# A change to a kernel

A Trainium2 kernel in raw Bass. Each change is traced through the code before it is run; then its result is given, and at the end why.

## The inputs

From the reference program:

~~~python
D_MODEL = 1024
BATCH = 1
SEQ = 512
DEPTH = 2
HEAD_DIM = 64
SB_HEADS = 8
SB_WIDTH = SB_HEADS * HEAD_DIM
SB_BLOCK = 128
LRU_WIDTH = 512
LRU_BLOCKS = 8
LRU_BLOCK_DIM = LRU_WIDTH // LRU_BLOCKS
LRU_C = 8.0
CONV_WIDTH = 4
AB_IN_WIDTH = 3 * SB_WIDTH + 2 * LRU_WIDTH
AB_MIX_WIDTH = SB_WIDTH + LRU_WIDTH
SWA_HEADS = 16
SWA_KV_HEADS = 4
SWA_GROUP = SWA_HEADS // SWA_KV_HEADS
SWA_WINDOW = 128
C_IN_WIDTH = (SWA_HEADS + 2 * SWA_KV_HEADS) * HEAD_DIM
C_MIX_WIDTH = SWA_HEADS * HEAD_DIM
ROPE_THETA = 10000.0
N_EXPERTS = 16
N_GROUPS = 4
GROUP_SIZE = N_EXPERTS // N_GROUPS
TOP_K = 2
D_FF = 512
PLE_DIM = 256
N_EVEN = (DEPTH + 1) // 2
N_ODD = DEPTH // 2
DEEPNORM_ALPHA = (2 * DEPTH) ** 0.25
DEEPNORM_BETA = (8 * DEPTH) ** -0.25
LN_EPS = 1e-5
kernel_name = "hybrid_sb_lru_swa_grouped_moe_deepnorm"
~~~

The reference program's inputs, by name, type and shape:

~~~text
x: float32 [1, 512, 1024]
p: float32 [2, 1, 512, 256]
positions: int32 [1, 512]
w_in_ab: float32 [1, 1024, 2560]
w_out_ab: float32 [1, 1024, 1024]
conv_w: float32 [1, 4, 512]
conv_b: float32 [1, 512]
lru_w_r: float32 [1, 8, 64, 64]
lru_b_r: float32 [1, 512]
lru_w_i: float32 [1, 8, 64, 64]
lru_b_i: float32 [1, 512]
lru_lambda: float32 [1, 512]
w_qkv_c: float32 [1, 1024, 1536]
w_out_c: float32 [1, 1024, 1024]
sinks_c: float32 [1, 16]
ln_mix_g: float32 [2, 1024]
ln_mix_b: float32 [2, 1024]
ln_ffn_g: float32 [2, 1024]
ln_ffn_b: float32 [2, 1024]
w_router: float32 [1024, 16]
b_router: float32 [16]
exp_w_gate: float32 [2, 16, 1024, 512]
exp_w_up: float32 [2, 16, 1024, 512]
exp_w_down: float32 [2, 16, 512, 1024]
ple_w_proj: float32 [2, 256, 1024]
ple_w_gate: float32 [2, 1024, 1024]
ple_b_gate: float32 [2, 1024]
~~~

## The kernel

This version passes the check below. Parts that the changes do not touch are left out, as marked.

~~~python
import concourse.bass as bass
from concourse import mybir
from contextlib import ExitStack
F32 = mybir.dt.float32
F32R = mybir.dt.float32r
BF16 = mybir.dt.bfloat16
I32 = mybir.dt.int32
ALU = mybir.AluOpType
ACT = mybir.ActivationFunctionType
AX = mybir.AxisListType
P = 128
D = 1024
S = 512
DEPTH = 2
NT = S // P
DC = D // P
# ... lines 17 to 19 left out
LRU = 512
LC = LRU // P
SWA_H, SWA_KV = 16, 4
GRP = SWA_H // SWA_KV
NE, NG, GS = 16, 4, 4
# ... lines 25 to 27 left out
ALPHA = (2 * DEPTH) ** 0.25
EPS = 1e-5
NEG = -1e30
SLOTS = 6
SLOT_W = DC * 512
# ... lines 33 to 46 left out
def trunk(nc, x, p, positions, w_in_ab, w_out_ab, conv_w, conv_b, lru_w_r, lru_b_r, lru_w_i,
# ... lines 48 to 50 left out
    with ExitStack() as ctx:
# ... lines 52 to 59 left out
        rounded = [nc.alloc_sbuf_tensor_at(f"rounded{k}", [P, DC, 512], F32R, offset=ring_at + k * SLOT_W * 4) for k in range(SLOTS)]
        x_high = nc.alloc_sbuf_tensor_at("x_high", [P, DC, S], F32R, offset=nc.sbuf_base - DC * S * 4)
        vec_mix = sb("vec_mix", [P, 2, D])
        w_bd = sb("w_bd", [P, 2, LC, P])
# ... lines 64 to 73 left out
        lru_p = sb("lru_p", [P, 8, LC])
        conv_p = sb("conv_p", [P, 4, LC])
        slots_bf = sb("slots_bf", [P, P], BF16)
        stri_bf = sb("stri_bf", [P, P], BF16)
        ones_bf = sb("ones_bf", [P, P], BF16)
        tok_id = sb("tok_id", [P, NT, 2], BF16)
# ... lines 80 to 91 left out
        bank = [ctx.enter_context(nc.psum_tensor(f"bank{i}", [P, 512], F32)) for i in range(8)]
        x_dram = [nc.dram_tensor(f"x_rows{i}", [S, D], F32).ap() for i in range(DEPTH)]
        y_dram = [[nc.dram_tensor(f"y_rows{i}_{w}", [NE * P, D], F32).ap() for w in range(WINDOWS)] for i in range(DEPTH)]
        def wk(at, n):
            return work[:, at:at + n]
# ... lines 97 to 100 left out
        def ple_raw(n):
            return slot(L_PLE[DEPTH - 1] + n).rearrange("p (c n) -> p c n", c=DC)
        def ring_times(n):
            return n // SLOTS + (n % SLOTS == 5)
        def proj_bank(n):
            return 2 + n % 4 if n < 16 else (5, 6, 7, 1)[n - 16]
        def slot(n):
            s = n % SLOTS
            return ring[:, s * SLOT_W:(s + 1) * SLOT_W]
        qT = wk(0, 2048).rearrange("p (c s) -> p c s", c=4)
        kT = wk(2048, 2048).rearrange("p (c s) -> p c s", c=4)
        v0 = wk(4096, 2048).rearrange("p (t n) -> p t n", t=NT)
        gr = wk(6144, 2048).rearrange("p (c s) -> p c s", c=LC)
        xr = wk(8192, 2048).rearrange("p (c s) -> p c s", c=LC)
        xc = wk(10240, 2048).rearrange("p (c s) -> p c s", c=LC)
        gi = wk(12288, 2048).rearrange("p (c s) -> p c s", c=LC)
        r_t = wk(14336, 512)
        r_d = wk(14848, 512)
        rows = work[0:36, 0:P]
        pos_row = work[32:36, P:2 * P].bitcast(I32)
        slot_i = wk(14336, P).bitcast(I32)
        turns_i = wk(14848, P).bitcast(I32).rearrange("p (t f) -> p t f", t=NT)
        zb = [wk(8192 + SEGW * i, SEGW) for i in range(3)]
        tb = [wk(12032 + SEGW * i, SEGW) for i in range(2)]
        raw = [wk(1280 * i, 1280) for i in range(2)]
        rope_a, rope_b = wk(2560, 1280), wk(3840, 1280)
        rot = [wk(5120 + 1536 * i, 1536) for i in range(2)]
        qT1 = wk(8192, 4096).rearrange("p (c s) -> p c s", c=8)
        kT1 = wk(12288, 2048).rearrange("p (c s) -> p c s", c=4)
        v1 = wk(14336, 1024).rearrange("p (t n) -> p t n", t=NT)
        sc = [wk(at, 1024).rearrange("p (h s) -> p h s", h=GRP) for at in (0, 1024, 6144)]
        pT1 = [wk(2048 + 1024 * i, 1024).rearrange("p (j n) -> p j n", j=2) for i in range(2)]
        y_sw = [wk(4096 + 1024 * i, 1024) for i in range(2)]
        vec_ffn = wk(0, 2048).rearrange("p (k n) -> p k n", k=2)
        b_ple = wk(2048, 1024)
        p_tok = wk(3072, 1024).rearrange("p (t n) -> p t n", t=NT)
        pT = wk(4096, 1024).rearrange("p (c s) -> p c s", c=2)
        xe = [wk(5120 + 1024 * i, 1024) for i in range(2)]
        xeT = [wk(7168 + 1024 * i, 1024).rearrange("p (c s) -> p c s", c=DC) for i in range(2)]
        hh = [wk(9216 + 512 * i, 512) for i in range(2)]
# ... lines 141 to 147 stand in the diff
        rsel = route[:, 0:64].rearrange("p (t e) -> p t e", t=NT)
        rwin = route[:, 64:96].bitcast(BF16).rearrange("p (t e) -> p t e", t=NT)
        wgt = route[:, 128:136].rearrange("p (k t) -> p k t", k=2)
        s_x = [sem(f"x_loaded{t}") for t in range(NT)]
        s_w0 = sem("first_weights_loaded")
        in_full = [sem(f"in_weights_loaded{k}") for k in range(5)]
        s_whi = sem("weights_high_ready")
        s_wlo = sem("weights_low_ready")
        s_xlo = sem("x_low_ready")
        s_small = sem("small_loaded")
        s_bd = sem("gates_loaded")
        s_vmix = sem("ln_mix_loaded")
        s_vffn = sem("ln_ffn_loaded")
        s_p = sem("p_loaded")
        s_posn = sem("positions_loaded")
        s_posf = sem("positions_cast")
        ring_full = [sem(f"ring_full{i}") for i in range(SLOTS)]
        s_ident = sem("ident_made")
        s_pool = sem("pool_step")
        s_const = sem("consts_made")
        s_dve = sem("dve_step")
        s_act = sem("act_step")
        tr_full = sem("transposed")
        tr_out = sem("transposed_copied")
        proj_full = sem("proj_summed")
        proj_out = sem("proj_copied")
        s_lrup = sem("lru_params_ready")
        s_conv = sem("conv_ready")
        gate_full = sem("lru_gates_summed")
        gate_out = sem("lru_gates_read")
        s_T = sem("lru_tanh_ready")
        s_u2 = sem("lru_u2_ready")
        s_sq = sem("lru_root_ready")
        s_lru = sem("lru_ready")
        z_full = sem("z_summed")
        z_out = sem("z_copied")
# ... lines 184 to 249 left out
        ov = {(i, w): [sem(f"ov_{n}_{i}_{w}") for n in ("enter", "loaded", "step", "written", "dve", "y_gathered", "x_gathered")]
              for i in range(DEPTH) for w in range(1, WINDOWS)}
# ... lines 252 to 272 left out
        def _(sp):
# ... lines 274 to 277 left out
            def last_use(n):
                for i in range(DEPTH):
# ... lines 280 to 338 left out
            for i in range(DEPTH):
# ... lines 340 to 352 left out
        def _(pe):
            mm, tr = nc.tensor.matmul, nc.tensor.transpose
# ... lines 355 to 382 left out
            def z_scores(h):
                r, c = HD * (h % 2), h // 2
                wait(pe, z_out, h)
                for kt in (0, 1, 3, 2):
                    o = SEG[kt]
                    b, o = bank[2 + o // 512], o % 512
                    last = mm(b[:, o:o + S - kt * P], kT[r:r + HD, c, kt * P:(kt + 1) * P], qT[r:r + HD, c, kt * P:S],
                              start=True, stop=True)
                last.then_inc(z_full, 1)
            for n in range(20):
                kind, j = n // 4, n % 4
                if n == 16:
                    pe.wait_ge(proj_out, 16)
                    pe.wait_ge(gate_out, 2 * LC)
# ... lines 397 to 399 left out
                pe.wait_ge(s_wlo, n + 1 if kind < 4 else 20)
# ... lines 401 to 403 left out
                hi, lo, cols = rounded[3 + kind % 2], rounded[kind % 3], slice(j * P, (j + 1) * P)
                xh, xl = x_high, rounded[5]
                for c in range(DC):
                    for k, (w, x_) in enumerate(((hi, xh), (hi, xl), (lo, xh))):
                        at_ = dict(start=c == 0 and k == 0, stop=c == DC - 1 and k == 2)
                        if kind < 4:
                            last = mm(o[:, :], w[:, c, cols], x_[:, c, :], **at_)
                        else:
                            last = mm(o[:, :], x_[:, c, cols], w[:, c, :], **at_)
                last.then_inc(proj_full, 1)
                if n in (7, 9, 11, 13):
                    c = (n - 7) // 2
                    if c == 0:
                        pe.wait_ge(s_bd, 16 * 7)
                        pe.wait_ge(s_const, 3)
                    pe.wait_ge(s_conv, c + 1)
                    for k in range(2):
                        wait(pe, gate_out, 2 * c - 1 + k)
                        mm(bank[6 + k][:, :], w_bd[:, k, c, :], xc[:, c, :], start=True, stop=True).then_inc(gate_full, 1)
            def after_sums(h):
# ... lines 424 to 426 left out
                for kt in (0, 1, 3, 2):
                    b, o = bank[5 + SEG[kt] // 512], SEG[kt] % 512
                    for k2 in range(kt, NT):
                        width = S - k2 * P
                        last = mm(b[:, o + (k2 - kt) * P:o + (k2 - kt) * P + width],
# ... lines 432 to 434 left out
            def weigh(h):
# ... lines 436 to 438 left out
                for kt in range(NT):
                    last = mm(bank[h % 2][:, kt * P:S], v0[:, kt, pair:pair + 2 * HD], zb[h % 3][:, SEG[kt]:SEG[kt] + S - kt * P],
                              start=kt == 0, stop=kt == NT - 1)
                last.then_inc(y_full, 1)
            def lru_part(K):
                t, n = divmod(K, 2)
                w = weights(L_OUT[0] + n)
                for c in range(LC):
                    mm(bank[2 + K][:, :], gr[:, c, t * P:(t + 1) * P], w[:, LC + c, :], start=c == 0, stop=False)
# ... lines 448 to 459 left out
                        lru_part(2)
                    weigh(h - 1)
            pe.wait_ge(y_out, SBH)
            def out_proj(i, t):
                for n in range(2):
                    K = 8 * i + 2 * t + n
                    w = weights(L_OUT[i] + n)
                    wait(pe, op_out, K - 3)
                    begun = i == 0 and K < 3
                    chunks = (list(range(DC)) if i == 1 else list(range(LC)) if begun else list(range(LC, DC)) + list(range(LC)))
                    for c in chunks:
                        src = gr[:, c - LC, :] if i == 0 and c >= LC else xT[:, c, :]
                        last = mm(bank[2 + K % 4][:, :], src[:, t * P:(t + 1) * P], w[:, c, :],
                                  start=c == chunks[0] and not begun, stop=c == chunks[-1])
                    last.then_inc(op_full, 1)
            def turn_normed(i, kind, t):
                pe.wait_ge(s_xln, 4 * (2 * i + kind) + t + 1)
                if i == DEPTH - 1 and kind == 1:
                    pe.wait_ge(s_xlo, 2 * NT + 2 * t)
                turn_x(t)
            def logits(i, t):
                for c in range(DC):
                    last = mm(bank[6][:, t * NE:(t + 1) * NE], xT[:, c, t * P:(t + 1) * P], w_rt[:, c, :],
                              start=c == 0, stop=c == DC - 1)
                if t == NT - 1:
                    last.then_inc(lg_full, 1)
            def out_and_turn(i):
                for t in range(NT + 2):
                    if t < NT:
                        out_proj(i, t)
                    if t >= 2:
                        xT_ready()
                        logits(i, t - 2)
                    if 1 <= t <= NT:
                        turn_normed(i, 0, t - 1)
            def table_sums(done, ready, value):
# ... lines 496 to 502 stand in the diff
                for b in range(2):
                    turn4(lambda k: p_tok[:, 2 * b + k % 2, (k // 2) * P:(k // 2 + 1) * P])
                pe.wait_ge(s_mask, i + 1)
                pe.wait_ge(tr_out, n_tr[0])
                for t in range(NT):
                    for t2 in range(t + 1):
                        mm(bank[7][:, t * NE:(t + 1) * NE], (stri_bf if t2 == t else ones_bf)[:, :], mask_bf[:, t2, :],
                           start=t2 == 0, stop=t2 == t)
                for t in range(NT):
                    last = mm(bank[7][:, NT * NE:(NT + 1) * NE], ones_bf[:, :], mask_bf[:, t, :], start=t == 0, stop=t == NT - 1)
                last.then_inc(rk_full, 1)
                table_sums(id_full, s_onehot, i + 1)
            def experts(i):
                N0 = NE * i
                L = L_MOE[i]
                def turn_xe(half, par, E):
                    b = bank[1 - half]
                    for k in range(4):
                        last = tr(b[:, k * P:(k + 1) * P], xe[par][:, 4 * half + k::DC], ident[:, :])
                    last.then_inc((xa_full, xb_full)[half], 1)
                def gate_up(par, E, n, j):
                    pe.wait_ge(xa_out, E + 1)
                    pe.wait_ge(xb_out, E + 1)
                    wait(pe, s_h, E - 1)
                    for k in range(2):
                        w = weights(n + k, j)
                        for c in range(DC):
                            last = mm(bank[2 + 2 * par + k][:, :], xeT[par][:, c, :], w[:, c, :], start=c == 0, stop=c == DC - 1)
                        last.then_inc((g_full, u_full)[k], 1)
                def turn_hidden(par, E):
                    pe.wait_ge(s_h, E + 1)
                    for k in range(FC):
                        last = tr(bank[0][:, k * P:(k + 1) * P], hh[par][:, k::FC], ident[:, :])
                    last.then_inc(ht_full, 1)
                def down(par, E, n, j, half):
                    if half == 0:
# ... lines 539 to 542 left out
                    for c in range(FC):
                        last = mm(bank[6 + half][:, :], hT[par][:, c * P:(c + 1) * P], w[:, c, half * 512:(half + 1) * 512],
# ... lines 545 to 575 left out
            def window(i, w):
# ... lines 577 to 579 left out
                with pe.Fori(0, NE) as e:
# ... lines 581 to 589 left out
                    for k in range(2):
                        for c in range(DC):
                            last = mm(bank[2 + k][:, :], xeT[0][:, c, :], slot(own + k)[:, c * 512:(c + 1) * 512], start=c == 0, stop=c == DC - 1)
# ... lines 593 to 598 left out
                    for k in range(2):
                        for c in range(FC):
                            last = mm(bank[6 + k][:, :], hT[0][:, c * P:(c + 1) * P], slot(own + 2)[:, c * D + k * 512:c * D + (k + 1) * 512],
# ... lines 602 to 604 left out
            def ple_and_turn(i):
                def gate(t, n):
# ... lines 607 to 610 left out
                    if i == DEPTH - 1:
                        pe.wait_ge(s_wlo, 20 + n + 1)
                        pe.wait_ge(s_xlo, 2 * NT + 2 * t + 2)
                        products = ((x_high, rounded[n]), (x_high, rounded[3 + n]), (rounded[2], rounded[n]))
                    else:
                        products = ((xT, w),)
                    for c in range(DC):
                        for k, (x_, w_) in enumerate(products):
                            last = mm(bank[2 + K % 4][:, :], x_[:, c, ts], w_[:, c, :], start=c == 0 and k == 0,
# ... lines 620 to 624 left out
                def embed(t, n):
# ... lines 626 to 628 left out
                    for c in range(2):
                        last = mm(bank[6 + n][:, :], pT[:, c, t * P:(t + 1) * P], w[:, c, n * 512:(n + 1) * 512],
# ... lines 631 to 637 left out
                for t in range(NT + 1):
# ... lines 639 to 646 left out
                    if i + 1 < DEPTH and t >= 1:
                        pe.wait_ge(s_px, 8 * i + 2 * t)
                        turn_x(t - 1)
            def qkv():
                xT_ready()
                for t in range(NT + 1):
                    if t < NT:
                        for n in range(3):
# ... lines 655 to 657 left out
                            for c in range(DC):
                                last = mm(bank[2 + K % 6][:, :], xT[:, c, t * P:(t + 1) * P], w[:, c, :], start=c == 0, stop=c == DC - 1)
# ... lines 660 to 664 left out
            def scores(u):
# ... lines 666 to 668 left out
                for g in (0, 2, 1, 3):
# ... lines 670 to 672 left out
                    last = mm(o, qT1[r:r + HD, h // 2, b * P:(b + 1) * P], kT1[r:r + HD, kv, lo:(b + 1) * P], start=True, stop=True)
                last.then_inc(sc_full, 1)
            def swa():
# ... lines 676 to 685 left out
                def weigh_v(u):
# ... lines 687 to 692 left out
                    for g in range(GRP):
                        for j in js:
                            last = mm(bank[6 + u % 2][:, g * HD:(g + 1) * HD], pT1[u % 2][:, j, g * P:(g + 1) * P],
# ... lines 696 to 715 left out
            for i in range(DEPTH):
# ... lines 717 to 728 left out
        def _(act):
# ... lines 730 to 744 left out
            for k, v in enumerate((conv_b, lru_b_r, lru_b_i, lru_lambda)):
                act.dma_start(rows[LC * k:LC * k + LC, :], v[0].rearrange("(c p) -> c p", p=P)).then_inc(s_small, 16)
# ... lines 747 to 749 left out
            act.wait_ge(s_const, 1)
            for k, w in enumerate((lru_w_r, lru_w_i)):
                for h in range(2):
                    act.dma_start(w_bd[h * HD:(h + 1) * HD, k, :, h * HD:(h + 1) * HD],
# ... lines 754 to 764 left out
            def high(n):
# ... lines 766 to 773 left out
                A(rounded[3 + k % 2][:, :, b], w_raw(k)[:, :, b], ACT.Copy).then_inc(s_whi, 1)
# ... lines 775 to 792 left out
            for n in range(20):
# ... lines 794 to 798 left out
                if n == 16:
                    act.wait_ge(s_u2, LC)
# ... lines 801 to 809 left out
                if n in (8, 10, 12, 14):
# ... lines 811 to 813 left out
                    act.wait_ge(gate_full, 2 * c + 1)
                    wait(act, s_u2, c)
                    A(r_t, bank[6][:, :], ACT.Tanh, scale=0.5, bias=lru_p[:, 1, c:c + 1]).then_inc(gate_out, 1)
                    act.wait_ge(gate_full, 2 * c + 2)
# ... lines 818 to 831 left out
            def moe_loads(i):
# ... lines 833 to 837 left out
                if i + 1 < DEPTH:
# ... lines 839 to 916 left out
            def ple(i):
# ... lines 918 to 920 left out
                def after(t):
                    if i + 1 < DEPTH:
# ... lines 923 to 927 left out
                if i == DEPTH - 1:
                    to = x_high
                    for n in range(2):
                        act.wait_ge(ring_full[(L_PLE[i] + n) % SLOTS], 16 * ring_times(L_PLE[i] + n))
                        A(rounded[n][:, :, :], ple_raw(n), ACT.Copy).then_inc(s_whi, 1)
# ... lines 933 to 982 left out
            for i in range(DEPTH):
# ... lines 984 to 994 left out
        def _(dve):
# ... lines 996 to 1003 left out
            def x_low(g):
# ... lines 1005 to 1007 left out
                V.tensor_tensor(rounded[5][at_], bank[(g + 1) % 2][:, :].rearrange("p (c s) -> p c s", c=4), x_high[at_].bitcast(F32),
                                ALU.subtract).then_inc(s_xlo, 1)
            def low(n):
                k, b = n // 4, slice(n % 4 * P, (n % 4 + 1) * P)
                dve.wait_ge(s_whi, n + 1)
                V.tensor_tensor(rounded[k % 3][:, :, b], w_raw(k)[:, :, b], rounded[3 + k % 2][:, :, b].bitcast(F32), ALU.subtract).then_inc(s_wlo, 1)
# ... lines 1014 to 1021 left out
            dve.wait_ge(s_const, 2)
            pos_f, frq = route[:, 0:4], band[:, 0:32]
            ang = route[:, 64:192].rearrange("p (t f) -> p t f", t=NT)
            link(V.tensor_tensor(ang, pos_f.unsqueeze(2).to_broadcast([P, NT, 32]),
                                 frq.unsqueeze(1).to_broadcast([P, NT, 32]), ALU.mult))
# ... lines 1027 to 1056 left out
            def decay(c):
# ... lines 1058 to 1063 left out
                V.scalar_tensor_tensor(gi[:, c, :], r_t, 2.0, r_t, ALU.subtract, ALU.mult).then_inc(s_u2, 1)
            for n in range(16):
                for m in split_at(n):
                    low(m)
                if 1 <= n < 1 + LC:
# ... lines 1069 to 1073 left out
            for c in range(LC):
# ... lines 1075 to 1089 left out
                last.then_inc(s_arg, 1)
            def y_copy(h):
                dve.wait_ge(y_full, h + 1)
                r = HD * (h % 2)
                V.tensor_copy(xT[r:r + HD, h // 2, :], bank[h % 2][r:r + HD, :]).then_inc(y_out, 1)
            softplus(0)
            for h in range(SBH + 1):
                if h + 1 < SBH:
                    softplus(h + 1)
                if h < SBH:
                    argument(h)
                if h >= 1:
                    y_copy(h - 1)
            def ln_stats(i, kind, t):
                for k in range(2):
                    last = V.bn_stats(st[:, t, k, :], x_tok[:, t, k * 512:(k + 1) * 512])
                link(last)
                link(V.bn_aggr(mv[:, t, :], st[:, t, :, :]))
                V.tensor_scalar(lnp[:, t, 0:1], mv[:, t, 1:2], EPS, None, ALU.add).then_inc(s_ve, 1)
            def ln_scale(i, kind, t, g, b):
                K = 4 * (2 * i + kind) + t + 1
                V.scalar_tensor_tensor(x_tok[:, t, :], x_tok[:, t, :], mv[:, t, 0:1], g, ALU.subtract, ALU.mult).then_inc(s_xc, 1)
                dve.wait_ge(s_xc, K)
                dve.wait_ge(s_rstd, K)
                V.scalar_tensor_tensor(x_tok[:, t, :], x_tok[:, t, :], lnp[:, t, 1:2], b, ALU.mult, ALU.add).then_inc(s_xln, 1)
            def add_and_norm(i):
                dve.wait_ge(s_vmix, 32 * (i + 1))
                for t in range(NT):
                    for n in range(2):
                        K = 8 * i + 2 * t + n
                        dve.wait_ge(op_full, K + 1)
                        xs = x_tok[:, t, n * 512:(n + 1) * 512]
                        last = V.scalar_tensor_tensor(xs, xs, ALPHA, bank[2 + K % 4][:, :], ALU.mult, ALU.add).then_inc(op_out, 1)
                    dve.wait_ge(op_out, 8 * i + 2 * t + 2)
                    ln_stats(i, 0, t)
                    ln_scale(i, 0, t, vec_mix[:, 0, :], vec_mix[:, 1, :])
# ... lines 1126 to 1133 stand in the diff
                link(V.tensor_copy(route[:, 192:224], bank[4][:, 0:2 * NE]))
                two = route[:, 192:224].rearrange("p (e k) -> p e k", k=2)
                return V.tensor_tensor(idx_i[:, :], two[:, :, 0], two[:, :, 1], ALU.add)
            def router(i):
                off = [14336 + 64]
                def tmp(n):
                    off[0] += n
                    return work[:, off[0] - n:off[0]]
                pr = r_probs
                te = pr.rearrange("p (t e) -> p t e", t=NT)
                gx = pr.rearrange("p (g x) -> p g x", x=GS)
                t1, c1, oh1, oh2, pr2, rk = (tmp(64) for _ in range(6))
                v3 = lambda a: a.rearrange("p (g x) -> p g x", x=GS)
                t3 = lambda a: a.rearrange("p (t e) -> p t e", t=NT)
                g1, g2, mk, gsum, geq, ohg, m1, m2 = (tmp(16) for _ in range(8))
                gm, p1, p2, den = (tmp(4) for _ in range(4))
                over = lambda a, n: a.unsqueeze(2).to_broadcast([P, a.shape[1], n])
                key = key4[:, :].unsqueeze(1).to_broadcast([P, NT * NG, GS])
                key_g = key4[:, :].unsqueeze(1).to_broadcast([P, NT, NG])
                def first_max(src3, mx, oh3, t3_, c3, mk_, n, key_):
                    link(V.tensor_reduce(mx, src3, AX.X, ALU.max))
                    link(V.tensor_tensor(t3_, src3, over(mx, n), ALU.is_equal))
                    link(V.tensor_tensor(c3, t3_, key_, ALU.mult))
                    link(V.tensor_reduce(mk_, c3, AX.X, ALU.max))
                    link(V.tensor_tensor(oh3, c3, over(mk_, n), ALU.is_equal))
                dve.wait_ge(lg_full, i + 1)
                link(V.tensor_tensor(te, bank[6][:, 0:NT * NE].rearrange("p (t e) -> p t e", t=NT),
                                     b_rt[:, :].unsqueeze(1).to_broadcast([P, NT, NE]), ALU.add))
                link(V.tensor_reduce(gm, te, AX.X, ALU.max))
                V.tensor_tensor(te, te, over(gm, NE), ALU.subtract).then_inc(s_lg, 1)
                dve.wait_ge(s_ex, i + 1)
                link(V.tensor_reduce(den, te, AX.X, ALU.add))
                link(V.reciprocal(den, den))
                link(V.tensor_tensor(te, te, over(den, NE), ALU.mult))
                first_max(gx, g1, v3(oh1), v3(t1), v3(c1), mk, GS, key)
                link(V.scalar_tensor_tensor(pr2, oh1, -4.0, pr, ALU.mult, ALU.add))
                first_max(v3(pr2), g2, v3(oh2), v3(t1), v3(c1), mk, GS, key)
                link(V.tensor_tensor(gsum, g1, g2, ALU.add))
                first_max(v3(gsum), gm, v3(ohg), v3(geq), v3(m1), p1, NG, key_g)
                V.tensor_tensor(v3(oh1), v3(oh1), over(ohg, GS), ALU.mult)
                V.tensor_tensor(m1, g1, ohg, ALU.mult)
                link(V.tensor_tensor(v3(oh2), v3(oh2), over(ohg, GS), ALU.mult))
                V.tensor_tensor(m2, g2, ohg, ALU.mult)
                V.tensor_tensor(mask_bf[:, :, :], t3(oh1), t3(oh2), ALU.add).then_inc(s_mask, 1)
                link(V.tensor_tensor(c1, oh1, oh2, ALU.add))
# ... lines 1179 to 1184 stand in the diff
                link(V.tensor_copy(rk, bank[7][:, 0:64]))
                link(V.tensor_reduce(p1, v3(m1), AX.X, ALU.add))
                link(V.tensor_reduce(p2, v3(m2), AX.X, ALU.add))
                link(V.tensor_tensor(den, p1, p2, ALU.add))
                link(V.reciprocal(den, den))
                V.tensor_tensor(wgt[:, 0, :], p1, den, ALU.mult)
                link(V.tensor_tensor(wgt[:, 1, :], p2, den, ALU.mult))
                link(V.tensor_reduce(m1[:, 0:1], bank[7][:, 64:80], AX.X, ALU.max))
                V.tensor_copy(most_i[:, :], m1[:, 0:1]).then_inc(s_most, 1)
                link(V.tensor_tensor(t3(t1), t3(rk), e_base[:, :].unsqueeze(1).to_broadcast([P, NT, NE]), ALU.add))
                for w in range(1, WINDOWS):
                    link(V.tensor_scalar(pr2, rk, float(w * P), float((NE - 1) * P), ALU.is_ge, ALU.mult))
                    link(V.tensor_tensor(t1, t1, pr2, ALU.add))
                for k, oh in enumerate((oh1, oh2)):
                    link(V.tensor_tensor(pr2, t1, oh, ALU.mult))
                    link(V.tensor_reduce(p1, t3(pr2), AX.X, ALU.add))
                    link(V.tensor_copy(pos_i[:, 0, k, :], p1))
                    for w in range(1, WINDOWS):
                        link(V.tensor_scalar(p1, p1, float(-NE * P), None, ALU.add))
                        link(V.tensor_scalar(p2, p1, 0.0, float(8 * NE * P), ALU.is_lt, ALU.mult))
                        link(V.tensor_tensor(pos_i[:, w, k, :], p1, p2, ALU.add))
            def experts(i):
                N0 = NE * i
                def hT_copy(par, E):
                    dve.wait_ge(ht_full, E + 1)
                    V.tensor_copy(hT[par], bank[0][:, :]).then_inc(ht_out, 1)
                def hidden(par, E):
                    dve.wait_ge(s_th, E + 1)
                    V.scalar_tensor_tensor(th[par], th[par], 1.0, bank[2 + 2 * par][:, :], ALU.add, ALU.mult).then_inc(s_hg, 1)
                    dve.wait_ge(s_hg, E + 1)
                    dve.wait_ge(u_full, E + 1)
                    V.scalar_tensor_tensor(hh[par], th[par], 0.5, bank[3 + 2 * par][:, :], ALU.mult, ALU.mult).then_inc(s_h, 1)
                hidden(0, N0)
                with dve.Fori(0, NE // 2 - 1) as j:
                    hT_copy(0, 2 * j + N0)
                    hidden(1, 2 * j + (N0 + 1))
# ... lines 1221 to 1233 left out
                one_hots(w, link_1).then_inc(step, 1)
                dve.wait_ge(step, 2)
                table(link_2).then_inc(step, 1)
                with dve.Fori(0, NE) as e:
                    def before(name):
                        dve.wait_ge(step, e * OV + (at[name] - 1))
                    before("silu")
                    V.scalar_tensor_tensor(th[0], th[0], 1.0, bank[2][:, :], ALU.add, ALU.mult).then_inc(step, 1)
                    before("h")
                    V.scalar_tensor_tensor(hh[0], th[0], 0.5, bank[3][:, :], ALU.mult, ALU.mult).then_inc(step, 1)
                    before("hT_out")
                    V.tensor_copy(hT[0], bank[0][:, :]).then_inc(step, 1)
                dve.wait_ge(step, OV * NE + OV_ROUTE)
            def combine_and_ple(i):
                dve.wait_ge(s_vffn, 48 * (i + 1))
                def combine(t):
                    y = yg[t % 2]
                    dve.wait_ge(s_xa, NT * i + t + 1)
                    dve.wait_ge(s_yg[t % 2], 32 * (2 * i + t // 2 + 1))
                    link(V.scalar_tensor_tensor(x_tok[:, t, :], y[:, 0, :], wgt[:, 0, t:t + 1], x_tok[:, t, :], ALU.mult, ALU.add))
                    V.scalar_tensor_tensor(x_tok[:, t, :], y[:, 1, :], wgt[:, 1, t:t + 1], x_tok[:, t, :], ALU.mult, ALU.add).then_inc(s_comb, 1)
                    dve.wait_ge(s_comb, NT * i + t + 1)
                    ln_stats(i, 1, t)
                    ln_scale(i, 1, t, vec_ffn[:, 0, :], vec_ffn[:, 1, :])
                def biased(t, n):
                    K = 8 * i + 2 * t + n
                    dve.wait_ge(pg_full, K + 1)
                    wait(dve, s_px, K - 1)
                    V.tensor_tensor(gt[n], bank[2 + K % 4][:, :], b_ple[:, n * 512:(n + 1) * 512], ALU.add).then_inc(s_pg, 1)
                def gated(t, n):
                    K = 8 * i + 2 * t + n
                    dve.wait_ge(s_pt, K + 1)
                    V.scalar_tensor_tensor(gt[n], gt[n], 1.0, bank[6 + n][:, :], ALU.add, ALU.mult).then_inc(s_pp, 1)
                    dve.wait_ge(s_pp, K + 1)
                    xs = x_tok[:, t, n * 512:(n + 1) * 512]
                    return V.scalar_tensor_tensor(xs, gt[n], 0.5, xs, ALU.mult, ALU.add).then_inc(s_px, 1)
# ... lines 1270 to 1275 stand in the diff
                        for a in range(2):
                            g = TR_PLE + 2 * t + a
                            at_ = (slice(None), slice(4 * a, 4 * a + 4), slice(t * P, (t + 1) * P))
# ... lines 1279 to 1289 stand in the diff
                    biased(t, 1)
                    gated(t, 0)
                    gated(t, 1)
                    if t + 2 < NT:
                        combine(t + 2)
                        tile_low(t + 2)
            def qkv():
                dve.wait_ge(s_rope, 3)
                for t in range(NT):
                    r = raw[t % 2]
                    dve.wait_ge(qkv_out, 3 * t + 3)
                    if t >= 2:
                        dve.wait_ge(tr_full, TR_QKV + 3 * (t - 1))
                    link(V.tensor_tensor(rope_a.rearrange("p (h f) -> p h f", f=32), r.rearrange("p (h f) -> p h f", f=32),
                                         cos_t[:, t, :].unsqueeze(1).to_broadcast([P, 40, 32]), ALU.mult))
                    dve.wait_ge(s_ropeb, t + 1)
                    V.tensor_tensor(rot[t % 2][:, 0:1024], rope_a[:, 0:1024], rope_b[:, 0:1024], ALU.add)
                    kd = rot[t % 2][:, 1024:1536].rearrange("p (k two d) -> p k two d", k=SWA_KV, two=2)
                    for c in range(2):
                        last = V.tensor_tensor(kd[:, :, c, :], rope_a[:, 1024:1280].rearrange("p (k d) -> p k d", d=HD),
                                               rope_b[:, 1024:1280].rearrange("p (k d) -> p k d", d=HD), ALU.add)
                    last.then_inc(s_rot, 1)
                    dve.wait_ge(s_rot, t + 1)
            def swa():
                def softmax_in(u):
                    b, kv = divmod(u, SWA_KV)
                    lo = 0 if b else P
                    s_, m = sc[u % 3], sm[:, u % 4, :]
                    dve.wait_ge(sc_full, u + 1)
                    wait(dve, pt_full, u - 2)
                    for k in range(2):
                        src = bank[2 + 2 * (u % 2) + k][:, :].rearrange("p (h s) -> p h s", h=2)
                        last = V.scalar_tensor_tensor(s_[:, k::2, lo:], src[:, :, lo:], HD ** -0.5,
                                                      band[:, lo:].unsqueeze(1).to_broadcast([P, 2, 2 * P - lo]), ALU.mult, ALU.add)
                    last.then_inc(sc_out, 1)
                    dve.wait_ge(sc_out, u + 1)
# ... lines 1326 to 1328 left out
                    V.tensor_tensor(m[:, 12:16], sinks[:, GRP * kv:GRP * (kv + 1)], m[:, 0:4], ALU.subtract).then_inc(s_nm, 1)
                def normed(u):
# ... lines 1331 to 1338 left out
                    V.tensor_tensor(y_sw[b % 2][:, kv * 256:(kv + 1) * 256].rearrange("p (h d) -> p h d", h=GRP),
                                         bank[6 + u % 2][:, 0:256].rearrange("p (h d) -> p h d", h=GRP),
                                         m[:, 16:20].unsqueeze(2).to_broadcast([P, GRP, HD]), ALU.mult).then_inc(pv_out, 1)
# ... lines 1342 to 1348 left out
            for i in range(DEPTH):
# ... lines 1350 to 1356 left out
                combine_and_ple(i)
        @block.gpsimd
        def _(pool):
            G = nc.gpsimd
            n_seq = [0]
            def link(inst):
                inst.then_inc(s_pool, 1)
                n_seq[0] += 1
                pool.wait_ge(s_pool, n_seq[0])
            def select(ap, op, fill, base, pattern, mult):
                return G.affine_select(out=ap, in_=ap, pattern=pattern, compare_op=op, fill=fill, base=base, channel_multiplier=mult)
            link(G.memset(ident[:, :], 0.0))
            select(ident[:, :], ALU.not_equal, 1.0, 0, [[-1, P]], 1).then_inc(s_ident, 1)
            G.memset(w_bd[:, :, :, :], 0.0).then_inc(s_const, 1)
            for f in range(32):
                last = G.memset(band[:, f:f + 1], 10000.0 ** (-f / 32))
            last.then_inc(s_const, 1)
            G.memset(neg_tri[:, :], -1.0)
            G.memset(neg_ones[:, :], -1.0)
            G.memset(stri_bf[:, :], 1.0)
            G.memset(ones_bf[:, :], 1.0)
            G.memset(mhalf[:, :], -0.5)
            for k in range(4):
                G.memset(key4[:, k:k + 1], float(4 - k))
            link(G.iota(slot_i, pattern=[[1, P]], base=0, channel_multiplier=0))
            link(G.tensor_copy(slots_bf[:, :], slot_i))
            link(G.iota(slot_i[:, 0:NE], pattern=[[P, NE]], base=0, channel_multiplier=0))
            link(G.tensor_copy(e_base[:, :], slot_i[:, 0:NE]))
            link(G.iota(slot_i[:, 0:NT], pattern=[[0, NT]], base=0, channel_multiplier=1))
            link(G.tensor_copy(tok_id[:, :, 0], slot_i[:, 0:NT]))
            link(G.iota(slot_i[:, 0:NT], pattern=[[P, NT]], base=0, channel_multiplier=0))
            link(G.tensor_copy(tok_id[:, :, 1], slot_i[:, 0:NT]))
            select(neg_tri[:, :], ALU.is_ge, 0.0, 0, [[-1, P]], 1)
            select(stri_bf[:, :], ALU.is_gt, 0.0, 0, [[1, P]], -1).then_inc(s_const, 1)
            pool.wait_ge(s_rope, 2)
            link(G.memset(band[:, :], 0.0))
# ... lines 1393 to 1398 stand in the diff
                last.then_inc(done, 1)
            def softplus_mask(h):
                pool.wait_ge(s_sp, h + 1)
                mask(tb[h % 2], s_spm)
            softplus_mask(0)
            for h in range(SBH):
                if h + 1 < SBH:
                    softplus_mask(h + 1)
                pool.wait_ge(s_w, h + 1)
                mask(zb[h % 3], s_wm)
            def inverse_root(i, kind, t):
                K = 4 * (2 * i + kind) + t + 1
                pool.wait_ge(s_ve, K)
                G.tensor_tensor(lnp[:, t, 1:2], lnp[:, t, 0:1], mhalf[:, :], ALU.pow).then_inc(s_rstd, 1)
            def gather(dst, rows, index, done, **bound):
                G.indirect_dma_start(dst, None, rows, bass.IndirectOffsetOnAxis(ap=index, axis=0), **bound).then_inc(done, 16)
            def experts(i):
                N0 = NE * i
                pool.wait_ge(s_idx, i + 1)
                pool.wait_ge(s_xd, 64 * (i + 1))
                for e in range(NE):
                    if e >= 2:
                        pool.wait_ge(xb_full, N0 + e - 1)
                    gather(xe[e % 2], x_dram[i], idx_i[:, e:e + 1], xe_full[e % 2])
            def window(i, w):
                _, loaded, step = ov[i, w][:3]
                for e in range(NE):
                    pool.wait_ge(step, OV * e + OV_ROUTE)
                    gather(xe[0], x_dram[i], idx_i[:, e:e + 1], ov[i, w][6])
                pool.wait_ge(step, OV * NE + OV_ROUTE)
                pool.wait_ge(ov[i, w][3], 16 * NE)
            def combine(i, most):
                for s in y_wr:
                    pool.wait_ge(s, 16 * (NE // 2) * (i + 1))
                def rows(t):
                    wait(pool, s_comb, NT * i + t - 1 if t >= 2 else 0)
                    for w in range(1, WINDOWS):
                        with pool.If(most > w * P):
                            for k in range(2):
                                gather(yg[t % 2][:, k, :], y_dram[i][w], pos_i[:, w, k, t:t + 1], ov[i, w][5],
                                       bounds_check=NE * P - 1, oob_is_err=False)
                            pool.wait_ge(ov[i, w][5], 32 * (t + 1))
                    for k in range(2):
                        gather(yg[t % 2][:, k, :], y_dram[i][0], pos_i[:, 0, k, t:t + 1], s_yg[t % 2],
# ... lines 1443 to 1448 stand in the diff
                        rows(t + 2)
            def rope():
                for t in range(NT):
                    r = raw[t % 2].rearrange("p (h two f) -> p h two f", two=2, f=32)
                    o = rope_b.rearrange("p (h two f) -> p h two f", two=2, f=32)
                    pool.wait_ge(qkv_out, 3 * t + 3)
                    wait(pool, s_rot, t)
                    for k in range(2):
                        last = G.tensor_tensor(o[:, :, k, :], r[:, :, 1 - k, :],
                                               sin_t[:, k, t, :].unsqueeze(1).to_broadcast([P, 20, 32]), ALU.mult)
                    last.then_inc(s_ropeb, 1)
            for i in range(DEPTH):
                if i == 1:
                    rope()
                for t in range(NT):
                    inverse_root(i, 0, t)
                experts(i)
                combine(i, overflow(pool, i, window))
_INS = ["x", "p", "positions", "w_in_ab", "w_out_ab", "conv_w", "conv_b", "lru_w_r", "lru_b_r", "lru_w_i",
        "lru_b_i", "lru_lambda", "w_qkv_c", "w_out_c", "sinks_c", "ln_mix_g", "ln_mix_b", "ln_ffn_g",
        "ln_ffn_b", "w_router", "b_router", "exp_w_gate", "exp_w_up", "exp_w_down", "ple_w_proj",
        "ple_w_gate", "ple_b_gate"]
def kernel(**inputs):
    import numpy as _np
    import concourse.bacc as _bacc
    from concourse import mybir as _mybir
    from concourse.bass_utils import run_bass_kernel_spmd as _run
    nc = _bacc.Bacc("TRN2", target_bir_lowering=False, num_devices=1)
    arrays, args = {}, []
    for name in _INS:
        a = _np.ascontiguousarray(inputs[name])
        arrays[f"in_{name}_dram"] = a
        args.append(nc.dram_tensor(f"in_{name}_dram", a.shape, _mybir.dt.from_np(a.dtype), kind="ExternalInput").ap())
    args.append(nc.dram_tensor("out_0_dram", (1, S, D), _mybir.dt.float32, kind="ExternalOutput").ap())
    trunk(nc, *args)
    r = _run(nc, [arrays], core_ids=[0])
    return r.results[0]["out_0_dram"]
~~~

## The check

Each version is built for the chip and then run in the instruction-level simulator with its race detector on. The run must end, and the outputs must be finite and agree with the reference within bounds. A version can fail by a data race, a semaphore race, a deadlock, NaN or inf, wrong values, a read of memory that it has not written, or a refusal by the build. The simulator fills memory that was never written with NaN and refuses most reads of bytes that still belong to an earlier tile.

## Change 1, to the kernel above

~~~diff
--- before.py
+++ after.py
@@ -141,7 +141,8 @@
         hT = [wk(10240 + 512 * i, 512) for i in range(2)]
         th = [wk(11264 + 512 * i, 512) for i in range(2)]
         yy = [wk(12288 + 1024 * i, 1024) for i in range(2)]
-        onehot = [wk(10240 + 1024 * t, 1024).bitcast(BF16).rearrange("p (e s) -> p e s", e=NE) for t in range(NT)]
+        onehot = [wk(10240 + 1024 * t, 1024).bitcast(BF16).rearrange("p (s e) -> p s e", e=NE) for t in range(NT)]
+        places = w_bd[:, :, :, :].rearrange("p k c o -> p (k c o)").bitcast(BF16).rearrange("p (s e) -> p s e", e=NE)
         yg = [wk(5120 + 2048 * i, 2048).rearrange("p (k n) -> p k n", k=2) for i in range(2)]
         gt = [wk(9216 + 512 * i, 512) for i in range(2)]
         r_probs = wk(14336, 64)
@@ -496,7 +497,7 @@
                 pe.wait_ge(ready, value)
                 for e in range(NE):
                     for t in range(NT):
-                        last = mm(bank[4][:, 2 * e:2 * e + 2], onehot[t][:, e, :], tok_id[:, t, :], start=t == 0, stop=t == NT - 1)
+                        last = mm(bank[4][:, 2 * e:2 * e + 2], onehot[t][:, :, e], tok_id[:, t, :], start=t == 0, stop=t == NT - 1)
                 last.then_inc(done, 1)
             def router(i):
                 pe.wait_ge(s_p, 16 * (i + 1))
@@ -1126,8 +1127,7 @@
             def one_hots(w, link=link):
                 link(V.tensor_scalar(rwin[:, :, :], rsel[:, :, :], float(-w * P), None, ALU.add))
                 for t in range(NT):
-                    last = V.tensor_tensor(onehot[t], rwin[:, t, :].unsqueeze(2).to_broadcast([P, NE, P]),
-                                           slots_bf[:, :].unsqueeze(1).to_broadcast([P, NE, P]), ALU.is_equal)
+                    last = V.tensor_tensor(onehot[t], places, rwin[:, t, :].unsqueeze(1).to_broadcast([P, P, NE]), ALU.is_equal)
                 return last
             def table(link=link):
                 sums = bank[4][:, 0:2 * NE].rearrange("p (e k) -> p e k", k=2)
@@ -1179,6 +1179,7 @@
                 dve.wait_ge(rk_full, i + 1)
                 link(V.scalar_tensor_tensor(rsel, t3(bank[7][:, 0:64]), 1.0, t3(c1), ALU.add, ALU.mult))
                 link(V.tensor_scalar(rsel, rsel, 1.0, None, ALU.subtract))
+                dve.wait_ge(s_const, 4)
                 one_hots(0).then_inc(s_onehot, 1)
                 dve.wait_ge(id_full, i + 1)
                 table().then_inc(s_idx, 1)
@@ -1270,6 +1271,7 @@
                 def weights_low(n):
                     if i == DEPTH - 1:
                         dve.wait_ge(s_whi, 20 + n + 1)
+                        dve.wait_ge(s_wlo, 20 + n)
                         V.tensor_tensor(rounded[3 + n][:, :, :], ple_raw(n), rounded[n][:, :, :].bitcast(F32), ALU.subtract).then_inc(s_wlo, 1)
                 def tile_low(t):
                     if i == DEPTH - 1:
@@ -1279,11 +1281,10 @@
                             dve.wait_ge(tr_out, g + 1)
                             V.tensor_tensor(rounded[2][at_], bank[g % 2][:, :].rearrange("p (c s) -> p c s", c=4),
                                             x_high[at_].bitcast(F32), ALU.subtract).then_inc(s_xlo, 1)
-                weights_low(0)
                 combine(0)
                 tile_low(0)
+                combine(1)
                 weights_low(1)
-                combine(1)
                 tile_low(1)
                 for t in range(NT):
                     biased(t, 0)
@@ -1393,6 +1394,8 @@
             link(select(band[:, :], ALU.is_ge, NEG, P, [[-1, 2 * P]], 1))
             link(select(band[:, :], ALU.is_gt, NEG, 0, [[1, 2 * P]], -1))
             G.tensor_scalar(sin_t[:, 0, :, :], sin_t[:, 1, :, :], -1.0, None, ALU.mult).then_inc(s_rope, 1)
+            pool.wait_ge(gate_full, 2 * LC)
+            G.tensor_copy(places, slots_bf[:, :].unsqueeze(2).to_broadcast([P, P, NE])).then_inc(s_const, 1)
             def mask(t, done):
                 for kt in range(NT):
                     last = select(t[:, SEG[kt]:SEG[kt] + P], ALU.is_gt, 0.0, 0, [[1, P]], -1)
@@ -1443,6 +1446,9 @@
                                bounds_check=NE * P - 1, oob_is_err=False)
                 rows(0)
                 rows(1)
+                if i == DEPTH - 1:
+                    pool.wait_ge(s_whi, 20 + 1)
+                    G.tensor_tensor(rounded[3][:, :, :], ple_raw(0), rounded[0][:, :, :].bitcast(F32), ALU.subtract).then_inc(s_wlo, 1)
                 for t in range(NT):
                     inverse_root(i, 1, t)
                     if t + 2 < NT:
~~~

### Trace

1. Hunks in order.
- `onehot[t]` becomes [P, s=128, e=16] over the same bytes, and `places` is a bf16 view of `w_bd`.
- `table_sums` takes the strided stationary operand `onehot[t][:, :, e]` into bank 4.
- `one_hots` compares `places` with `rwin` broadcast over slots.
- The DVE router waits `s_const` 4.
- `weights_low` gains a wait on `s_wlo` 20 + n.
- In `combine_and_ple`, `weights_low(0)` leaves DVE and `weights_low(1)` moves behind `combine(1)`.
- Pool waits `gate_full` 8, fills `places` and raises `s_const`.
- In layer 1, Pool's `combine` waits `s_whi` 21, writes `rounded[3]` and raises `s_wlo`.

2. Shapes. `wk(10240 + 1024 * t, 1024)` is 1024 fp32, hence 2048 bf16, which is 128 × 16. `w_bd` is [P, 2, 4, 128], 1024 elements. It carries no dtype argument, like `vec_mix`; the definition of `sb` is left out. The fp32 reading fits its matmul against fp32 `xc`. That gives 2048 bf16, again [128, 16]. The DVE operands are all [P, 128, 16], with `rwin[:, t, :]` at a zero step in the middle. No new storage is allocated.

3. Values. Is the table the same?
- `places[p, s, e]` = s, since `slots_bf` holds 0..127 in its free index and is broadcast over e; 0..127 are exact in bf16.
- So `onehot[t][p, s, e]` = (s == rwin[p, t, e]), the old array transposed in its free dims.
- For e = 0, column s sits at element 16s; for e = 7 at 16s + 7; for e = 15 at 16s + 15, the last being 127·16 + 15 = 2047, inside the tile.
- The stationary operand is [128, 128] and the output [128 slots, 2] at `bank[4][:, 2e:2e+2]`, as before.
- The 16-element column step is an ordinary free-dim step; the Trainium skill's TensorE page even allows steps to 1024 for fast weight load.
- Groups remain sequential, four matmuls per e, so each `start` that clears bank 4's bits comes after the previous group has closed.

4. Does overwriting `w_bd` race with its readers?
- The readers are `mm(bank[6 + k][:, :], w_bd[:, k, c, :], ...).then_inc(gate_full, 1)` at n = 7, 9, 11, 13: counts 1–2, 3–4, 5–6, 7–8.
- `pool.wait_ge(gate_full, 2 * LC)` is 8, which is the last read; matmuls complete in order.
- The loading DMAs are complete earlier, because PE waits `s_bd` 16·7 before its first gate matmul.
- The gates belong to the first layer only, and no printed line touches `w_bd` afterwards.
- Pool's own read of `slots_bf` lies behind several `link` waits after its write.

5. Can Pool's new wait hang?
- The gate matmuls need `s_bd`, `s_const` 3, `s_conv` and `gate_out`.
- `s_const` 3 comes from the `stri_bf` select, earlier on Pool; the w_bd memset's count 1, for ACT's loads, is earlier still.
- `gate_out` is raised by ACT tanh steps that wait on `gate_full` and `s_u2`, and `s_u2` by DVE `decay`.
- What Pool issues after the wait are softplus and weight masks, which serve the attention stage; the n = 13 gates precede the n = 16 value projections. PE's lines 397–399 and DVE's 1069–1073 are left out, but no printed gate dependency uses a mask.
- Pool's `s_rope` 3 increment is in front of the wait.

6. `s_const` counting: Pool alone raises it in the printed lines, to 1, 2, 3, then 4. The printed waits are 1 (ACT), 2 (DVE) and 3 (PE); the fourth increment follows `gate_full` 8, itself behind PE's wait for 3. `dve.wait_ge(s_const, 4)` stands directly before `one_hots(0)`, DVE's first read of `places`. Windows' `one_hots(w, link_1)` are later on DVE. In layer 1 the value is still 4 and `places` unchanged.

7. `s_wlo` now has two producers. Could a wait be met by the wrong one?
- DVE raises it to 20 during the projections.
- Pool raises 21 in layer 1; DVE waits 20 + 1 = 21 before raising 22.
- PE's `gate` waits 21 for n = 0 and 22 for n = 1.
- DVE's 22 cannot come before Pool's 21, so 21 always means `rounded[3]` and 22 means both. The projection waits (at most 20) are long over: Pool reaches this point after layer 1's expert outputs. The added wait closes this.

8. The Pool subtraction's bytes.
- `rounded[k]` aliases ring slot k. `L_PLE` is left out, so the exact slot of `ple_raw(0)` is not printed; the operands are the ones DVE used.
- `rounded[0]` comes from `A(rounded[n][:, :, :], ple_raw(n), ACT.Copy).then_inc(s_whi, 1)`, where ACT first waited `ring_full`. `pool.wait_ge(s_whi, 21)` therefore orders both the load and ACT's read of raw 0, even if slot 3 is raw 0 itself and the write is in place.
- Could PE still read expert weights in slot 3? Pool has waited all `y_wr` counts for the layer and run its overflow windows, so it is no earlier than the old DVE position.
- All operands lie in SBUF, which GpSimd may access. Both inputs are 4-byte fp32, the output fp32r; shapes are [P, 8, 512]. The Trainium skill does not say anything against an fp32r output there. The subtraction runs elementwise on each core's own partitions.

9. The moved DVE blocks. Does a cycle appear?
- Pool: rows(0), rows(1) need no combine of this layer (`s_comb` NT·i at t < 2), then the `s_whi` 21 wait, then `inverse_root(1, 1, 0)`.
- DVE's `combine(0)` needs that root. ACT's 21 was formerly waited by DVE before `combine(0)`, so it cannot depend on `combine(0)`; nothing new circles.
- t = 0: `combine(0)`, `tile_low(0)`. t = 1: `combine(1)` needs Pool's second root, after rows(2) which waits `s_comb` NT + 1, given by `combine(0)`. Then `weights_low(1)` waits 21, already on Pool's queue before the roots.
- PE's gate of tile 0 for n = 1 needs 22, and DVE raises it before `tile_low(1)`, as in the old order; `combine(1)` waits no gate sum. t = 2, 3 follow in the untouched loop.

10. `tile_low(0)` is no longer preceded by DVE's `s_whi` 21 wait. Is its write to `rounded[2]` still ordered after expert reads of slot 2? `combine(0)` waits `s_yg`, whose gathers follow all `y_wr` writes, hence the last down matmul. `x_high` is covered by `tr_out` g + 1. `weights_low(1)` keeps its own `s_whi` 22.

11. Weighing. No fault emerged. The riskiest new access is Pool's overwriting of `w_bd` as `places`, closed by `pool.wait_ge(gate_full, 2 * LC)` and, on the reading side, `dve.wait_ge(s_const, 4)`. Second is the shared `s_wlo`, closed by `dve.wait_ge(s_wlo, 20 + n)`. The residual doubt is in left-out lines and in the fp32r output on GpSimd. The forecast is that this version will pass.

Verdict before the run: it passes the check (chance of passing: 84 in 100).

### Result

The version passed the check.

## Why change 1 passed

A near version produced NaN or inf:

~~~text
NonfiniteError: w_bd has 262 nan elements, 0.099945068359375%
~~~

From that version to this one:

~~~diff
--- before.py
+++ after.py
@@ -1180,4 +1180,5 @@
                 link(V.scalar_tensor_tensor(rsel, t3(bank[7][:, 0:64]), 1.0, t3(c1), ALU.add, ALU.mult))
                 link(V.tensor_scalar(rsel, rsel, 1.0, None, ALU.subtract))
+                dve.wait_ge(s_const, 4)
                 one_hots(0).then_inc(s_onehot, 1)
                 dve.wait_ge(id_full, i + 1)
@@ -1394,4 +1395,6 @@
             link(select(band[:, :], ALU.is_gt, NEG, 0, [[1, 2 * P]], -1))
             G.tensor_scalar(sin_t[:, 0, :, :], sin_t[:, 1, :, :], -1.0, None, ALU.mult).then_inc(s_rope, 1)
+            pool.wait_ge(gate_full, 2 * LC)
+            G.tensor_copy(places, slots_bf[:, :].unsqueeze(2).to_broadcast([P, P, NE])).then_inc(s_const, 1)
             def mask(t, done):
                 for kt in range(NT):
~~~

`places` is not a new buffer but a bf16 view of `w_bd`, which holds the gate weights until the last gate matmul. The comparison in `one_hots` is right only if the slot numbers replace those weights, after the matmuls have read them and before DVE reads the view.

Two waits hold this. `pool.wait_ge(gate_full, 2 * LC)` is 8, the count of the last `w_bd[:, k, c, :]` matmul. `dve.wait_ge(s_const, 4)` orders the first read behind the fill, since Pool's earlier printed increments end at 3.

The near version lacks both waits and the fill, so `one_hots` compares against the weights read as bf16. The message fits: the view has 128 × 2048 = 262144 elements, and 262 of them is 0.09994507%. Half of the 131072 fp32 words are block-diagonal weights. Each gives one low half that acts as arbitrary bits, and about one in 256 has an all-ones exponent: 65536 / 256 = 256. That origin is likely; the message gives only the buffer, the count and the share.

The rule comes from the code and the message: the reinterpreted bytes must be written under the new meaning before they are read. A fill without `gate_full` was not run. The pass settles nothing about the chip.

The trace in hindsight. The forecast was right. Steps 4 and 6 decided it: the last weight read is `gate_full` 8, and the slot numbers are complete at `s_const` 4. Step 11 named this overwrite as the riskiest access; the near version has no overwrite at all, so its message shows only that the fill is needed. Step 9 misreads one wait: in `wait(pool, s_comb, NT * i + t - 1 if t >= 2 else 0)` the value at t < 2 is 0, not NT·i; its conclusion, that rows(0) and rows(1) need no combine of this layer, stands. Steps 5, 8, 9 and 10 rested partly on left-out lines: the hidden PE and DVE lines, `L_PLE`, ACT's `ple`, and `overflow`. The pass settles, for the simulator and build, the open doubts about a hang at Pool's new wait, the fp32r output on GpSimd and the shared `s_wlo`.

To carry over. When a change views a used buffer under a new dtype and meaning, find the fill that rewrites those bytes, the wait that puts it after the last old reader, and the wait that puts the first new reader after it.
